# A change to a kernel

A Trainium2 kernel in raw Bass. Each change is traced through the code before it is run; then its result is given, and at the end why.

## The inputs

From the reference program:

~~~python
D_MODEL = 1024
BATCH = 1
SEQ = 512
DEPTH = 1
GRID_W = 64
CTX_LEN = 256
DN_HEADS = 8
DN_HEAD_DIM = 128
DN_WIDTH = DN_HEADS * DN_HEAD_DIM
SHORT_CONV = 5
CHUNK = 64
POOL_GROUPS = 4
POOL_WINDOWS = (2, 4, 8, 16)
POOL_WIDTH = D_MODEL
POOL_GROUP_DIM = POOL_WIDTH // POOL_GROUPS
D_MIX = DN_WIDTH + POOL_WIDTH
PROJ_SIZES = (3 * DN_WIDTH, 4 * DN_HEADS, DN_WIDTH, POOL_WIDTH, POOL_WIDTH)
D_PROJ = sum(PROJ_SIZES)
PROJ_SPLITS = tuple(int(s) for s in np.cumsum(PROJ_SIZES)[:-1])
EPS = 1e-6
DEPTH_2 = 2
N_HEADS = 8
HEAD_DIM = 64
ATTN_WIDTH = N_HEADS * HEAD_DIM
CONV_CH = 512
CONV_K = 31
D_FF = 2816
D_PLE = 256
Q_BLOCK = 128
FFN_RES = 0.5
Q0 = 0
K0 = Q0 + ATTN_WIDTH
V0 = K0 + ATTN_WIDTH
F0 = V0 + ATTN_WIDTH
C0 = F0 + N_HEADS
GA0 = C0 + 2 * CONV_CH
GC0 = GA0 + D_MODEL
IN_COLS = GC0 + D_MODEL
_drawn_inputs = setup_inputs
def setup_inputs(seed=0):
    out = dict(first_inputs(seed))
    for name, value in second_inputs(seed + 1).items():
        if name != "x":
            out[name + "_2"] = value
    return out
def setup_inputs(seed=0):
    import zlib
    import numpy as np
    out = dict(_drawn_inputs(seed))
    spreads = {}
    factors = {'ctx': 3.077, 'c_ctx': 3.66, 'b_mod': 4.848, 'conv_b_2': 3.861, 'g_ple_2': 5.145}
    for name, (base, spread) in spreads.items():
        noise = np.random.default_rng([zlib.crc32(name.encode()), seed]).standard_normal(out[name].shape)
        drawn = base * np.exp(spread * noise) if base else spread * noise
        out[name] = __import__('jax').numpy.asarray(drawn.astype(out[name].dtype))
    for name, factor in factors.items():
        out[name] = (out[name] * factor).astype(out[name].dtype)
    return out
~~~

## The kernel

This version passes the check below. Parts that the changes do not touch are left out, as marked.

~~~python
from collections import namedtuple
from contextlib import ExitStack
from itertools import chain, islice
import numpy as np
import concourse.bass as bass
from concourse import mybir
F32 = mybir.dt.float32
F32R = mybir.dt.float32r
ACT = mybir.ActivationFunctionType
ALU = mybir.AluOpType
AX = mybir.AxisListType
class Names:
# ... lines 13 to 17 left out
        self.engine, self.sem, self.base, self.n = engine, sem, 0, 0
# ... lines 19 to 32 left out
FT = D_FF // 128
# ... lines 34 to 40 left out
PLAIN_PAIRS = 2
HALF_PAIRS = FT - PLAIN_PAIRS
# ... lines 43 to 73 left out
def make_common(nc, K, first_slab, first_evic):
    S = K.S
    K.layer_slab, K.layer_evic = first_slab, first_evic
    slabs, evics = layer_place(None, 1), layer_place(None, 2)
    K.slab = lambda l, phase: first_slab + slabs * l + layer_place(phase, 1)
    K.evic = lambda l, phase: first_evic + evics * l + layer_place(phase, 2)
    def stream(sp, s0, source, n, l, cols, start=0):
        with sp.Fori(0, n // 2) as i:
# ... lines 82 to 86 left out
    K.stream = stream
# ... lines 88 to 95 left out
    K.split_hi, K.split_lo = split_hi, split_lo
# ... lines 97 to 101 left out
    K.mm3 = mm3
def make_layer_memory(nc, K, at):
    def put(name, shape, dtype=F32, where=None):
        nonlocal at
        size = 4 * int(np.prod(shape[1:]))
        offset = at if where is None else where
        t = nc.alloc_sbuf_tensor_at(name, shape, dtype, offset=offset)
        if where is None:
            at += -(-size // 32) * 32
        return t
    K.gains = put("gains", [128, 8 * (4 * LAYERS + 1)])
    K.cw = put("conv_taps", [128, LAYERS * 4 * CONV_TAPS])
    K.cbias = put("conv_bias", [128, LAYERS * 4])
    K.gconv = put("conv_gain", [128, LAYERS * 4])
    K.bf = put("forget_bias", [8, LAYERS])
    K.fgain = put("block_gain", [128, 8])
    K.future = put("future", [128, 128])
    K.futr = put("future_r", [128, 128], F32R, at - 512)
    K.identr = put("identity_r", [128, 128], F32R)
    K.wf = put("forget_weights", [128, 8, 8])
    K.negmax = put("negmax", [128, 8])
    K.rowsum = put("rowsum", [128, 8])
    K.rowinv = put("rowinv", [128, 8])
    K.layer_x = at
    K.xgh = put("x_hi", [128, 8, 512], F32R)
    K.xgl = put("x_lo", [128, 8, 512], F32R)
    K.rstd = put("rstd", [128, 512])
    K.std = K.pb[7]
    K.sqsum = put("square_sum", [128, 512])
    K.sqtmp = put("squares", [128, 512])
    u = at
    K.layer_u = u
    K.hid_h = put("hidden_hi", [128, FT, 512], F32R)
    K.hid_l = put("hidden_lo", [128, FT, 512], F32R)
    K.sqfirst = put("first_square_sum", [128, 512], F32, u + 6144)
    K.sqw = put("weighted_squares", [128, 512], F32, u + 8192)
    K.gates = put("gates", [128, 16, 512], F32, u)
    K.mg_h = put("merged_hi", [128, 8, 512], F32R, u)
    K.mg_l = put("merged_lo", [128, 8, 512], F32R, u + 16384)
    K.glu = put("glu", [128, 4, 30 + 512], F32, u + 32768)
    K.cy = put("conv_out", [128, 4, 512], F32, u + 32768 + 8672)
    K.ao_h = put("attended_hi", [128, 4, 512], F32R, u + 49664)
    K.ao_l = put("attended_lo", [128, 4, 512], F32R, u + 57856)
    K.cv_h = put("conved_hi", [128, 4, 512], F32R, u + 66048)
    K.cv_l = put("conved_lo", [128, 4, 512], F32R, u + 74240)
    K.outt = put("out_tiles", [128, 8, 512], F32, u)
    K.crstd = put("conv_rstd", [128, 512], F32, u + 82432)
    K.fc = put("forget_sum", [8, 512], F32, u + 86528)
    assert 86528 + 2048 <= 2 * 45056
    x = at
    K.qt = put("queries", [128, 512])
    K.kt = put("keys", [128, 512])
    K.qts = [K.qt, put("queries_odd", [128, 512], F32, u + 66048)]
    K.kts = [K.kt, put("keys_odd", [128, 512], F32, u + 68096)]
    K.vt = put("values", [128, 512])
    K.vtok = put("values_by_token", [128, 4, 128])
    K.wf_h = put("forget_hi", [128, 8, 128], F32R, x)
    K.wf_l = put("forget_lo", [128, 8, 128], F32R, x + 4096)
    K.p_h = put("embed_hi", [128, 2, 512], F32R, x)
    K.p_l = put("embed_lo", [128, 2, 512], F32R, x + 4096)
    y = at
    K.cb = [put("forget_rows0", [128, 512]), put("forget_rows1", [128, 512])]
    K.p_in = put("embed_in", [128, 2, 512], F32, y)
    z = at
    K.lg = [put("logits0", [128, 512]), put("logits1", [128, 512])]
    K.pr = [put("probs0", [128, 512]), put("probs1", [128, 512])]
    K.fx = put("forget_logits", [8, 512], F32, z)
    K.fe = put("forget_exp", [8, 512], F32, z + 2048)
    K.onerow = put("ones_row", [8, 512], F32, z + 4096)
    w = at
    assert w + 16384 <= TOP
    K.pt = [put("probs_by_key", [128, 4, 512]), put("probs_by_key_odd", [128, 4, 512], F32, w + 8192)]
    K.t1 = put("t1", [128, 512], F32, w)
    K.t2 = put("t2", [128, 512], F32, w + 2048)
    K.silu = put("silu", [128, 512], F32, w + 4096)
    K.g = put("g", [128, 512], F32, w + 6144)
    K.sig = [(K.t1, K.t2), (K.pr[0], K.pr[1])]
    K.ma = put("merge_attention", [128, 512], F32, z)
    K.mc = put("merge_convolution", [128, 512], F32, z + 2048)
    K.rawq = [put("raw_pair0", [128, 2048], F32, K.wbase), put("raw_pair1", [128, 2048], F32, TOP - 8192)]
    K.bh = put("block_hi", [128, 5, 512], F32R, K.wbase + 11264 + 32)
    K.bl5 = put("block_lo", [128, 5, 512], F32R, K.wbase + 22528 + 32)
    K.bxh = put("plain_block_hi", [128, 2, 512], F32R, TOP - 16384)
    K.bxl = put("plain_block_lo", [128, 2, 512], F32R, TOP - 12288)
    K.frstd = put("first_rstd", [128, 512], F32, TOP - 18432)
    K.s5 = put("fifth_product", [128, 256], F32, TOP - 19456)
    assert TOP - 19456 >= w + 4096
    K.sh = [put(f"sum_hi{i}", [128, 4, 256], F32R, x + 8192 * i) for i in range(2)]
    K.sl = [put(f"sum_lo{i}", [128, 4, 256], F32R, x + 8192 * i + 4096) for i in range(2)]
# ... lines 191 to 193 left out
    K.xg = put("plain_x", [128, 8, 512], F32, u + 45056 + 4 * 2048)
    K.sf = put("sums", [128, 4, 4, 256], F32, u + 45056 + 12 * 2048)
    K.df = put("differences", [128, 2, 512], F32, u + 20 * 2048)
    K.df4 = put("difference_last", [128, 512], F32, u + 45056 + 21 * 2048)
    return at
SEMS = ("held fg_ready slab_done evac raw_read wh_ready xgh_ready xg_ready ss_ready std_ready rstd_ready "
        "sq_zeroed sq_made sq_added silu_ready g_ready hidh_ready hid_ready forget_step tap_done "
# ... lines 201 to 219 left out
    return HALF_SEMS[name][1]
def make_sems(nc, ctx):
    raw_full = [ctx.enter_context(nc.semaphore("raw_full0")), ctx.enter_context(nc.semaphore("raw_full1"))]
    mod_full = [ctx.enter_context(nc.semaphore(f"mod_full{i}")) for i in range(4)]
    own = [ctx.enter_context(nc.semaphore(n)) for n in SEMS]
    return Semaphores(*own, raw_full, mod_full, *[own[SEMS.index(n)] for n, _ in HALF_SEMS.values()])
def start_credits(pool, S):
    for s in (S.slab_done, S.evac, S.raw_read, S.std_ready, S.rstd_ready, S.sq_added, S.silu_ready, S.g_ready,
              S.hid_ready, S.wf_ready, S.glu_ready, S.vtok_ready, S.pe_ready, S.ptp_ready, S.ptc_ready,
              S.at_ready, S.ao_ready, S.merged, S.gu_ready,
              S.head_ready, S.bt_ready, S.dd_ready, S.bl_ready, S.p_ready, S.pp_ready, S.w_ready, S.e_ready):
        pool.sem_inc(s, CREDIT)
    pool.sem_inc(S.neg_ready, NEG_CREDIT)
def make_shared_memory(nc, K, ctx):
    at = -(-nc.sbuf_base // 32) * 32
    def put(name, shape, dtype=F32):
        nonlocal at
        t = nc.alloc_sbuf_tensor_at(name, shape, dtype, offset=at)
        at += -(-4 * int(np.prod(shape[1:])) // 32) * 32
        return t
    K.hbase = at
    K.h = put("h", [128, 8, 512])
    K.wbase = at
    K.raw = put("weights_raw", [128, 2, 1408])
    K.wh = put("weights_hi", [128, 2, 1408], F32R)
    K.wl = put("weights_lo", [128, 2, 1408], F32R)
# ... lines 246 to 251 stand in the diff
def tape(w, order=None, k=None):
    kt = w.shape[0] // 128
    t = w.reshape(kt, 128, -1, 128).transpose(2, 1, 0, 3)
    if order is not None:
        t = t[order]
    return t.reshape(t.shape[0], 128, kt * 128)
def long_tape(w, parts):
    kt = w.shape[0] // 128
    t = w.reshape(parts, kt // parts, 128, -1, 128).transpose(3, 0, 2, 1, 4)
    return t.reshape(t.shape[0] * parts, 128, -1)
def columns(v):
    return np.ascontiguousarray(v.reshape(-1, 128).T)
def layer_arrays(A):
    r = {}
    L = LAYERS
    half = [x for i in range(FT) for x in (i, FT + i)]
    mixer = [x for i in range(4) for x in (12 + i, 16 + i)]
    mixer += [0, 4, 8]
    for p in range(3):
        mixer += [p + 1, p + 5, p + 9, 20 + 3 * p, 21 + 3 * p, 22 + 3 * p]
    mixer += [29, 30, 31, 32, 33, 34, 35]
    w_in = A["w_in_2"]
    f0 = 3 * 512
    no_f = np.concatenate([w_in[:, :, :f0], w_in[:, :, f0 + 8:]], axis=2)
    r["w_f"] = w_in[:, :, f0:f0 + 8].reshape(L, 8, 128, 8).transpose(0, 2, 1, 3).reshape(L, 128, 64)
    r["w_mix"] = np.concatenate([tape(no_f[l], mixer) for l in range(L)])
# ... lines 278 to 331 left out
TAIL += tuple(("first", m) for m in range(4, 8)) + tuple(("second", m) for m in range(8))
# ... lines 333 to 349 left out
def make_first_memory(nc, K, at):
    def put(name, shape, dtype=F32, where=None):
        nonlocal at
        size = -(-4 * int(np.prod(shape[1:])) // 32) * 32
        t = nc.alloc_sbuf_tensor_at(name, shape, dtype, offset=at if where is None else where)
        if where is None:
            at += size
        return t
    gaps = [K.wbase + t * 11264 + s * 5632 + 4096 for t in range(3) for s in range(2)]
    K.level = put("level_mask", [128, 2, 64], F32, gaps[0])
    K.half = put("halves", [128, 2], F32, gaps[1])
    K.pair_raw = put("row_pairs_raw", [128, 16], F32, gaps[1] + 32)
    K.pair = put("row_pairs", [128, 16], F32R, gaps[1] + 96)
    K.sumrows = [put(f"sum_rows{i}", [128, 128], F32R, gaps[i] + 512) for i in range(2)]
    K.incl = [put(f"chunk_mask{d}", [128, 128], F32, gaps[d] + 1024) for d in range(2)]
    K.wk = put("short_taps", [128, 24 * SHORT], F32, gaps[2] + 1024)
    K.negeg = put("minus_exp_sum", [128, TILES, 16], F32, gaps[3] + 1024)
    K.tail_s = put("tail_decay", [128, TILES, 16], F32, gaps[4] + 1024)
    K.later = put("not_included", [128, 2, 128], F32R, gaps[2])
    K.later_raw = put("not_included_raw", [128, 2, 128], F32, gaps[3])
    K.ncum = put("log_beta_less_sum", [128, TILES, 16], F32, gaps[5] + 1024)
    hn = K.layer_x
    K.hnh = put("normed_hi", [128, 8, ALLT], F32R, hn)
    K.hnl = put("normed_lo", [128, 8, ALLT], F32R, hn + 24576)
    at = hn + 49152
    ot = at
    K.ot = put("delta_out", [128, HEADS, 4, 128])
    K.hstd = put("head_std", [128, 32])
    K.n2 = put("key_square_inverse", [128, TILES, 2])
    K.knorm = put("key_norm", [128, TILES, 2])
    K.tail2 = put("tail_by_square", [128, TILES, 4])
    K.fq = put("query_floor", [128, HEADS, 4])
    K.cum = put("log_decay_sum", [128, TILES, 16])
    K.logd = put("log_decay", [128, TILES, 16])
# ... lines 384 to 419 left out
    end = at
# ... lines 421 to 432 left out
    end = at
# ... lines 434 to 468 left out
    K.psil = [put(f"pool_gate{m}", [128, TOK], F32, end - 8192 + 2048 * m) for m in range(4)]
    K.os = put("head_square", [128, 4, 128], F32, t0 + 36352)
    K.upad.append(put("grid3", [128, GRID_H, PADW], F32, t0 + 38400))
    assert t0 + 40960 <= end
    assert end <= SBUF_END, end
# ... lines 474 to 484 left out
def delta_block(K):
# ... lines 486 to 546 left out
    def act_start(act):
# ... lines 548 to 550 left out
        nc.scalar.activation(K.cvec[:, :, :], K.cvec[:, :, :], ACT.Silu).then_inc(S.prep_ready, 1)
# ... lines 552 to 562 left out
        for n, w in ((0, TOK), (1, CTX)):
            act.wait_ge(S.nsum_ready, n + 1)
            nc.scalar.activation(pb[4 + n][:, 0:w], pb[4 + n][:, 0:w], ACT.Sqrt, bias=K.eps[:, 0:1], scale=1.0 / D)\
# ... lines 566 to 623 left out
    def act_gate(act, m, early=False):
# ... lines 625 to 630 left out
        nc.scalar.activation(K.zsil[m][:, :], pb[m % 2][:, :], ACT.Silu).then_inc(S.evac, 1)
# ... lines 632 to 646 left out
    def act_head(act, G, i):
        w = ALLT if HEAD_SLABS[i][0] else TOK
        act.wait_ge(S.conv_ready, 6 * G + i + 1)
        nc.scalar.activation(head_out(G, i), K.acc[i % 2][:, 0:w], ACT.Silu).then_inc(S.head_ready, 1)
# ... lines 651 to 789 left out
    def act_tail(act):
# ... lines 791 to 799 left out
        for i, (kind, m) in LATE:
# ... lines 801 to 806 left out
            if kind == "second" and m == 0:
                act.wait_ge(S.fg_ready, 3)
            if kind == "second" and m == 7:
# ... lines 810 to 838 left out
            elif kind == "p":
                if m > 3:
                    act.wait_ge(S.zs_used, gates_until(8 + m - 4))
                nc.scalar.activation(K.psil[m % 4][:, :], pb[slot][:, :], ACT.Silu).then_inc(S.evac, 1)
            elif kind == "second" and m < 7:
# ... lines 844 to 846 left out
    def final_act(act):
        act.wait_ge(S.nsum_ready, 11)
        nc.scalar.activation(K.frstd[:, :], pb[6][:, :], ACT.Sqrt, bias=K.eps[:, 0:1], scale=1.0 / D).then_inc(S.nstd_ready, 1)
# ... lines 850 to 1114 left out
    def dve_tail(dve):
# ... lines 1116 to 1126 left out
        for i, (kind, m) in LATE:
            a = TAIL_SLAB + i
            if kind == "second":
# ... lines 1130 to 1137 left out
            if kind == "second" and m < 7:
# ... lines 1139 to 1493 left out
    def pe_tail(pe):
        for i, (kind, m) in LATE:
# ... lines 1496 to 1510 left out
            else:
                half = int(kind == "second")
# ... lines 1513 to 1521 left out
                if kind == "second" and m == 0:
# ... lines 1523 to 1637 left out
def transformer_layers(K):
    nc, S = K.nc, K.S
    pb, h, xgh, xgl, rstd = K.pb, K.h, K.xgh, K.xgl, K.rstd
# ... lines 1641 to 1673 left out
    def act_std(act, q):
        act.wait_ge(S.ss_ready, q + 1)
        act.wait_ge(S.rstd_ready, q + CREDIT)
        eps = K.epseps if q == 0 else K.eps
        nc.scalar.activation(K.std[:, :], pb[7][:, :], ACT.Sqrt, bias=eps[:, 0:1],
                             scale=1.0 / D).then_inc(S.std_ready, 1)
    def dve_rstd(dve, q, v):
        dve.wait_ge(S.std_ready, q + 1 + CREDIT)
        dve.wait_ge(S.evac, v + 2)
        nc.vector.reciprocal(rstd[:, :], K.std[:, :]).then_inc(S.rstd_ready, 1)
        dve.wait_ge(S.rstd_ready, q + 1 + CREDIT)
# ... lines 1685 to 1696 left out
    def half_out(p, name):
        start = 1536 * p + {"b_left": 0, "a_left": 512, "b_right": 768, "a_right": 1024}[name]
        return banks[:, start:start + 256]
    def half_rows(p, name):
        start, step = {"a": (512, 512), "b": (0, 768)}[name]
        return bass.AP(tensor=banks[:, :].tensor, offset=1536 * p + start, ap=[[4096, 128], [step, 2], [1, 256]])
    def two(x):
        return x.rearrange("p (t c) -> p t c", c=256)
    def blocks(x):
        return x.rearrange("p (b c) -> p b c", c=512)
    def ff_pe(pe, l, w):
        q = norm_index(l, 2 * w)
        f = 2 * l + w
        s0, v0 = K.slab(l, ("ff1in", "ff2in")[w]), K.evic(l, ("ff1in", "ff2in")[w])
        def project(n, bank, xs):
            pe.wait_ge(S.raw_read, s0 + n + 1 + CREDIT)
            if n < 2:
                pe.wait_ge(S.evac, v0 + n + 1)
            else:
                pe.wait_ge(S.evac, v0 + CREDIT)
            for k in range(8):
                if xs:
                    pe.wait_ge(S.xg_ready, 8 * q + k + 1)
                last = mm3(pb[bank][:, :], n % 2, k, xgh[:, k, :], xgl[:, k, :], k == 0, k == 7)
            last.then_inc(S.slab_done, 1)
        project(0, 0, True)
        if q > 0:
            pe_sum_squares(pe, q)
        project(1, 4, False)
        project(2, 3, False)
        if q == 0:
            pe_sum_squares(pe, q)
            K.final_pe(pe)
        for bank in (1, 2):
            nc.tensor.matmul(pb[bank][:, :], K.identr[:, :], xgh[:, 0, :], start=True, stop=True)
        project(3, 5, False)
        def product(out, hi, lo, x, start=False):
            for k in range(4):
                a = slice(128 * k, 128 * k + 128)
                nc.tensor.matmul(out, hi[:, a], x[0][:, k, :], start=start and k == 0, stop=False, skip_group_check=True)
                nc.tensor.matmul(out, hi[:, a], x[1][:, k, :], start=False, stop=False, skip_group_check=True)
                last = nc.tensor.matmul(out, lo[:, a], x[0][:, k, :], start=False, stop=(k == 3), skip_group_check=True)
            return last
        def half_pair(j, p, first=False, end=False):
            n = HALF_PAIRS * f + j - PLAIN_PAIRS
            def sums(i):
                if first:
                    pe.wait_ge(S.suml_ready, left("suml_ready") + 4 * f + i)
                return K.sh[i - 1], K.sl[i - 1]
            def block(i):
                return K.bh[:, i, :], K.bl5[:, i, :]
            pe.wait_ge(S.raw_read, s0 + 2 * j + 1 + CREDIT)
            product(pb[6][:, 0:256], *block(B11), half_x("11"), True).then_inc(S.product_done, 1)
            if first:
                pe.wait_ge(S.rstd_ready, q + 1 + CREDIT)
            product(pb[7][:, 0:256], *block(FIRST), sums(1), True).then_inc(S.product_done, 1)
            def second():
                pe.wait_ge(S.diff_ready, left("diff_ready") + 2 * n + 1)
                pe.wait_ge(S.seeded, left("seeded") + 4 * n + 1)
                product(half_out(p, "a_right"), *block(SECOND), sums(2)).then_inc(S.product_done, 1)
            def plain():
                pe.wait_ge(S.raw_read, s0 + 2 * j + 2 + CREDIT)
                pe.wait_ge(S.seeded, left("seeded") + 4 * n + 1)
                product(half_out(p, "a_left"), K.bxh[:, 0, :], K.bxl[:, 0, :], half_x("12")).then_inc(S.product_done, 1)
            second()
            plain()
            pe.wait_ge(S.seeded, left("seeded") + 4 * n + 3)
            product(half_out(p, "a_right"), *block(THIRD), sums(3)).then_inc(S.product_done, 1)
            if not end:
                product(half_out(p, "b_left"), K.bxh[:, 1, :], K.bxl[:, 1, :], sums(4)).then_inc(S.slab_done, 1)
            pe.wait_ge(S.seeded, left("seeded") + 4 * n + 4)
            pe.wait_ge(S.diff_ready, left("diff_ready") + 2 * n + 2)
            product(half_out(p, "a_right"), *block(FOURTH), half_x("22")).then_inc(S.slab_done, 1)
            if end:
                product(half_out(p, "b_left"), K.bxh[:, 1, :], K.bxl[:, 1, :], sums(4)).then_inc(S.slab_done, 1)
        if q == 0:
            pe.wait_ge(S.nstd_ready, 11)
        half_pair(PLAIN_PAIRS, 0, True)
        with pe.Fori(0, HALF_PAIRS // 2 - 1) as i:
            for p in (1, 0):
                half_pair(2 * i + PLAIN_PAIRS + 2 - p, p)
        half_pair(FT - 1, 1, end=True)
# ... lines 1779 to 1791 left out
        with pe.Fori(1, 4) as i:
            for par in range(2):
                out_tile(2 * i + par, par, False)
    def ff_act(act, l, w):
        q = norm_index(l, 2 * w)
        f = 2 * l + w
        s0, v0 = K.slab(l, ("ff1in", "ff2in")[w]), K.evic(l, ("ff1in", "ff2in")[w])
        s1, v1 = K.slab(l, ("ff1out", "ff2out")[w]), K.evic(l, ("ff1out", "ff2out")[w])
        if w == 0:
            act.wait_ge(S.slab_done, s0 + CREDIT)
            for m in range(8):
                plain_x(act, q, m)
        def plain_hi(slot):
            act.wait_ge(S.ahead_full, left("ahead_full") + 16 * (f + 1))
            act.wait_ge(S.slab_done, s0 + slot + 3)
            nc.scalar.activation(K.wh[:, slot, 0:1024], raw_pair[1][:, 1024 * slot:1024 * slot + 1024], ACT.Copy).then_inc(S.wh_ready, 1)
        def sum_hi(i):
            act.wait_ge(S.sum_made, left("sum_made") + 4 * f + i)
            if i == 3:
                act.wait_ge(S.ss_ready, q + 1)
                if q == 0:
                    act.wait_ge(S.nsum_ready, 11)
            if i == 4:
                act.wait_ge(S.slab_done, s0 + 4 + CREDIT)
            nc.scalar.activation(K.sh[i - 1][:, :, :], K.sf[:, i - 1, :, :], ACT.Copy).then_inc(S.sumh_ready, 1)
        def silu(j, plain=False):
            act.wait_ge(S.evac, v0 + 2 * j + (3 if plain else 4))
# ... lines 1819 to 1825 stand in the diff
        def number(j):
            return HALF_PAIRS * f + j - PLAIN_PAIRS
        def first_hi(j, p, start=False):
            n = number(j)
            act.wait_ge(S.diff_made, left("diff_made") + 4 * n + 2)
            if start:
                act.wait_ge(S.slab_done, s0 + 2 * j - 1 + CREDIT)
            else:
                act.wait_ge(S.product_done, left("product_done") + 5 * n - 3)
            nc.scalar.activation(K.bh[:, 0:2, :], raw_pair[p][:, :].rearrange("p (s c) -> p s c", c=1024)[:, :, 0:512], ACT.Copy)\
                .then_inc(S.wh_ready, 1)
        def plain_block_hi(j, p):
            act.wait_ge(S.slab_done, s0 + 2 * j - 1 + CREDIT)
            nc.scalar.activation(K.bxh[:, :, :], raw_pair[p][:, :].rearrange("p (s c) -> p s c", c=1024)[:, :, 512:1024], ACT.Copy)\
                .then_inc(S.wh_ready, 1)
        def second_hi(j, start=False):
            n = number(j)
            act.wait_ge(S.diff_made, left("diff_made") + 4 * n + 3)
            if start:
                act.wait_ge(S.slab_done, s0 + 2 * j + CREDIT)
            else:
                act.wait_ge(S.product_done, left("product_done") + 5 * n)
            nc.scalar.activation(K.bh[:, 2:4, :], K.df[:, :, :], ACT.Copy).then_inc(S.diffh_ready, 1)
        def fourth_hi(j):
            act.wait_ge(S.diff_made, left("diff_made") + 4 * number(j) + 4)
            act.wait_ge(S.slab_done, s0 + 2 * j + CREDIT)
            nc.scalar.activation(K.bh[:, 4, :], K.df4[:, :], ACT.Copy).then_inc(S.diffh_ready, 1)
        def seed_a(j, p):
            act.wait_ge(S.product_done, left("product_done") + 5 * number(j) + 1)
            act.wait_ge(S.evac, v0 + 2 * j)
            nc.scalar.activation(half_rows(p, "a"), wide(pb[6][:, 0:256], 1, 2), ACT.Copy).then_inc(S.seeded, 1)
        def keep_fifth(j, start=False):
            act.wait_ge(S.product_done, left("product_done") + 5 * number(j) + 2)
            if not start:
                act.wait_ge(S.evac, v0 + 2 * j + 1)
            nc.scalar.activation(K.s5[:, :], pb[7][:, 0:256], ACT.Copy).then_inc(S.seeded, 1)
# ... lines 1862 to 1871 stand in the diff
            if end:
                act.wait_ge(S.raw_full[0], 8 * s0 + 16 * (FT // 2) + 16)
                nc.scalar.activation(K.wh[:, 0, 0:1408], K.raw[:, 0, 0:1408], ACT.Copy).then_inc(S.wh_ready, 1)
            else:
                first_hi(j + 1, 1 - p)
            seed_b(j, p, "b_right", 5)
            if not end:
                second_hi(j + 1)
                plain_block_hi(j + 1, 1 - p)
# ... lines 1881 to 1886 stand in the diff
            silu(1, True)
            hidden_hi(0)
            keep_fifth(j, True)
            sum_hi(4)
            seed_b(j, p, "b_left", 3)
            fourth_hi(j)
            hidden_hi(1)
            seed_b(j, p, "b_right", 5)
            first_hi(j + 1, 1 - p)
            second_hi(j + 1)
            plain_block_hi(j + 1, 1 - p)
        plain_hi(0)
        if q > 0:
            act_std(act, q)
        sum_hi(1)
        sum_hi(2)
        plain_hi(1)
        if q == 0:
# ... lines 1905 to 1913 stand in the diff
        silu(FT - 1, True)
        act.wait_ge(S.raw_full[1], 8 * s0 + 16 * (FT // 2) + 16)
        act.wait_ge(S.slab_done, s1 + 1)
        nc.scalar.activation(K.wh[:, 1, 0:1408], K.raw[:, 1, 0:1408], ACT.Copy).then_inc(S.wh_ready, 1)
        act.sem_inc(S.raw_full[0], 16 * (FT // 2))
        act.sem_inc(S.raw_full[1], 16 * (FT // 2))
        hidden_hi(FT - 1)
        def out_tile(m, cols):
            split_hi(act, s1 + 2 * m + 2, 0, cols)
            act_gain(act, q + 1, m, v1 + m)
            split_hi(act, s1 + 2 * m + 3, 1, cols)
        out_tile(0, 1408)
        (forget_act, embed_act)[w](act, l)
        with act.Fori(1, 7) as m:
            out_tile(m, 1408)
        out_tile(7, 1024 if w == 0 else 1280)
    def ff_dve(dve, l, w):
        q = norm_index(l, 2 * w)
        f = 2 * l + w
        s0, v0 = K.slab(l, ("ff1in", "ff2in")[w]), K.evic(l, ("ff1in", "ff2in")[w])
        s1, v1 = K.slab(l, ("ff1out", "ff2out")[w]), K.evic(l, ("ff1out", "ff2out")[w])
        def number(j):
            return HALF_PAIRS * f + j - PLAIN_PAIRS
        def plain_lo(slot):
            dve.wait_ge(S.wh_ready, s0 + slot + 3)
            nc.vector.tensor_tensor(K.wl[:, slot, 0:1024], raw_pair[1][:, 1024 * slot:1024 * slot + 1024],
                                    K.wh[:, slot, 0:1024].bitcast(F32), ALU.subtract).then_inc(S.raw_read, 1)
        def sum_of(i):
            if i == 1:
                dve.wait_ge(S.plain_ready, left("plain_ready") + 8 * f + 8)
                a, b, op = K.xg[:, 0:4, 256:512], K.xg[:, 4:8, 256:512], ALU.add
            elif i == 3:
                a, b, op = K.xg[:, 0:4, 0:256], K.xg[:, 0:4, 256:512], ALU.subtract
            elif i == 2:
                dve.wait_ge(S.sum_made, left("sum_made") + 4 * f + 1)
                a, b, op = K.sf[:, 0, :, :], K.xg[:, 0:4, 0:256], ALU.subtract
            else:
                dve.wait_ge(S.sum_made, left("sum_made") + 4 * f + 2)
                a, b, op = K.xg[:, 4:8, 0:256], K.sf[:, 1, :, :], ALU.subtract
            nc.vector.tensor_tensor(K.sf[:, i - 1, :, :], a, b, op).then_inc(S.sum_made, 1)
        def sum_lo(i):
            dve.wait_ge(S.sumh_ready, left("sumh_ready") + 4 * f + i)
            nc.vector.tensor_tensor(K.sl[i - 1][:, :, :], K.sf[:, i - 1, :, :], K.sh[i - 1][:, :, :].bitcast(F32), ALU.subtract)\
                .then_inc(S.suml_ready, 1)
        def scale_plain(j):
            dve.wait_ge(S.slab_done, s0 + 2 * j + 1 + CREDIT)
            dve.wait_ge(S.g_ready, FT * f + j + CREDIT)
            nc.vector.tensor_tensor(K.t1[:, :], pb[3 * j][:, :], rstd[:, :], ALU.mult).then_inc(S.evac, 2)
        def gate_plain(j):
            dve.wait_ge(S.slab_done, s0 + 2 * j + 2 + CREDIT)
            dve.wait_ge(S.silu_ready, FT * f + j + 1 + CREDIT)
            dve.wait_ge(S.hid_ready, FT * f + j + CREDIT)
            nc.vector.tensor_tensor(K.t2[:, :], pb[4 + j][:, :], K.t1[:, :], ALU.mult).then_inc(S.g_ready, 1)
        def sum_b(j, p, end=False):
            dve.wait_ge(S.slab_done, s0 + 2 * j + (2 if end else 1) + CREDIT)
            dve.wait_ge(S.seeded, left("seeded") + 4 * number(j) + 4)
            dve.wait_ge(S.hid_ready, FT * f + j + CREDIT)
            nc.vector.tensor_tensor(two(K.t2[:, :]), half_rows(p, "b"), wide(K.s5[:, :], 1, 2), ALU.add).then_inc(S.evac, 1)
        def scale_a(j, p, end=False):
            dve.wait_ge(S.slab_done, s0 + 2 * j + (1 if end else 2) + CREDIT)
            nc.vector.tensor_tensor(two(K.t1[:, :]), half_rows(p, "a"), two(rstd[:, :]), ALU.mult).then_inc(S.evac, 1)
        def gate(j):
            dve.wait_ge(S.silu_ready, FT * f + j + 1 + CREDIT)
            dve.wait_ge(S.evac, v0 + 2 * j + 4)
            nc.vector.tensor_tensor(K.t2[:, :], K.t1[:, :], K.t2[:, :], ALU.mult).then_inc(S.g_ready, 1)
        def hidden_lo(j):
            dve.wait_ge(S.hidh_ready, FT * f + j + 1)
            nc.vector.tensor_tensor(hid_l[:, j, :], K.t2[:, :], hid_h[:, j, :].bitcast(F32),
                                    ALU.subtract).then_inc(S.hid_ready, 1)
        def differences(j, p):
            n = number(j)
            w11, _, w12, w22 = (raw_pair[p][:, 512 * i:512 * i + 512] for i in range(4))
            dve.wait_ge(S.raw_full[p], 8 * s0 + 16 + 8 * (j - p))
            dve.wait_ge(S.diff_ready, left("diff_ready") + 2 * n - 1)
            nc.vector.tensor_tensor(K.df[:, 1, :], w22, w12, ALU.subtract).then_inc(S.diff_made, 1)
            nc.vector.tensor_tensor(w12, w12, w11, ALU.subtract).then_inc(S.diff_made, 1)
        def second(j, p):
            dve.wait_ge(S.diff_made, left("diff_made") + 4 * number(j) + 2)
            nc.vector.tensor_tensor(K.df[:, 0, :], raw_pair[p][:, 1536:2048], raw_pair[p][:, 1024:1536], ALU.subtract)\
                .then_inc(S.diff_made, 1)
        def fourth(j, p):
            dve.wait_ge(S.diff_made, left("diff_made") + 4 * number(j) + 3)
            nc.vector.tensor_tensor(K.df4[:, :], raw_pair[p][:, 512:1024], K.df[:, 0, :], ALU.subtract).then_inc(S.diff_made, 1)
        def first_lo(j, p):
            dve.wait_ge(S.wh_ready, s0 + 2 * j + 1)
            nc.vector.tensor_tensor(K.bl5[:, 0:2, :], raw_pair[p][:, :].rearrange("p (s c) -> p s c", c=1024)[:, :, 0:512],
                                    K.bh[:, 0:2, :].bitcast(F32), ALU.subtract).then_inc(S.raw_read, 1)
        def plain_block_lo(j, p):
            dve.wait_ge(S.wh_ready, s0 + 2 * j + 2)
            nc.vector.tensor_tensor(K.bxl[:, :, :], raw_pair[p][:, :].rearrange("p (s c) -> p s c", c=1024)[:, :, 512:1024],
                                    K.bxh[:, :, :].bitcast(F32), ALU.subtract).then_inc(S.raw_read, 1)
        def second_lo(j):
            dve.wait_ge(S.diffh_ready, left("diffh_ready") + 2 * number(j) + 1)
            nc.vector.tensor_tensor(K.bl5[:, 2:4, :], K.df[:, :, :], K.bh[:, 2:4, :].bitcast(F32), ALU.subtract)\
                .then_inc(S.diff_ready, 1)
        def fourth_lo(j):
            dve.wait_ge(S.diffh_ready, left("diffh_ready") + 2 * number(j) + 2)
            nc.vector.tensor_tensor(K.bl5[:, 4, :], K.df4[:, :], K.bh[:, 4, :].bitcast(F32), ALU.subtract).then_inc(S.diff_ready, 1)
        def half_pair(j, p, end=False):
            plain_block_lo(j, p)
            gate(j - 1)
            if not end:
                differences(j + 1, 1 - p)
            fourth_lo(j)
            if not end:
                second(j + 1, 1 - p)
                fourth(j + 1, 1 - p)
            hidden_lo(j - 1)
            if not end:
                first_lo(j + 1, 1 - p)
                second_lo(j + 1)
                sum_b(j, p)
                scale_a(j, p)
            else:
                split_lo(dve, s1, 0, 1408)
                scale_a(j, p, True)
# ... lines 2030 to 2042 stand in the diff
            scale_plain(1)
            second_lo(j)
            sum_lo(3)
            hidden_lo(0)
            gate_plain(1)
# ... lines 2048 to 2055 stand in the diff
            sum_b(j, p)
            scale_a(j, p)
        sum_of(1)
        sum_of(2)
        plain_lo(0)
        sum_of(3)
        sum_of(4)
        sum_lo(1)
        sum_lo(2)
        plain_lo(1)
        first_half_pair(PLAIN_PAIRS, 0)
        with dve.Fori(0, HALF_PAIRS // 2 - 1) as i:
            for p in (1, 0):
                half_pair(2 * i + PLAIN_PAIRS + 2 - p, p)
        half_pair(FT - 1, 1, end=True)
        gate(FT - 1)
        split_lo(dve, s1 + 1, 1, 1408)
        hidden_lo(FT - 1)
        def out_tile(m, par, cols):
            split_lo(dve, s1 + 2 * m + 2, 0, cols)
            if q == 0:
                K.final_dve(dve, m)
            dve.wait_ge(S.slab_done, s1 + 2 * m + 2 + CREDIT)
            grown = left("grown_ready") + 8 * (f + (f > 0)) + (2 * m if q == 0 else m)
            nc.vector.scalar_tensor_tensor(out=K.t1[:, :], in0=pb[par][:, :], scalar=FFN_RES,
                                           in1=rstd[:, :], op0=ALU.mult, op1=ALU.mult).then_inc(S.grown_ready, 1)
            dve.wait_ge(S.grown_ready, grown + (2 if q == 0 else 1))
            nc.vector.tensor_tensor(h[:, m, :], K.t1[:, :], h[:, m, :], ALU.add).then_inc(S.evac, 1)
# ... lines 2084 to 2091 left out
        else:
            with dve.Fori(1, 3) as i:
# ... lines 2094 to 2110 left out
    def ff_pool(pool, l, w):
        q = norm_index(l, 2 * w)
        f = 2 * l + w
        v0, v1 = K.evic(l, ("ff1in", "ff2in")[w]), K.evic(l, ("ff1out", "ff2out")[w])
# ... lines 2115 to 2118 left out
        with pool.Fori(1, 8) as m:
            pool_square(pool, q + 1, m, v1 + m)
    def mix_pe(pe, l):
# ... lines 2122 to 2129 left out
        s0, v0 = K.slab(l, "c"), K.evic(l, "c")
        pe_project(pe, s0, v0, 0, 3)
        pe_sum_squares(pe, q)
        pe_project(pe, s0 + 1, v0 + 1, 1)
        pe_project(pe, s0 + 2, v0 + 1, 0)
        pe_project(pe, s0 + 3, v0 + 3, 1)
        with pe.Fori(2, 4) as i:
            for slot in range(2):
                pe_project(pe, s0 + 2 * i + slot, v0 + 2 * i + slot, slot)
# ... lines 2139 to 2222 left out
        with pe.Fori(1, 4) as i:
# ... lines 2224 to 2248 left out
        with pe.Fori(1, 4) as i:
            for slot in range(2):
                wo(2 * i + slot, slot)
    def mix_act(act, l):
        q = norm_index(l, 1)
        s0, v0 = K.slab(l, "c"), K.evic(l, "c")
        def glu(i, first):
# ... lines 2256 to 2259 left out
            act.wait_ge(S.evac, v0 + 2 * i + 4)
            act.wait_ge(S.glu_ready, 4 * l + i + CREDIT)
            nc.scalar.activation(K.silu[:, :], K.t2[:, :], ACT.Sigmoid).then_inc(S.glus_ready, 1)
        glu(0, True)
        with act.Fori(1, 4) as i:
# ... lines 2265 to 2322 left out
        nc.scalar.activation(pb[2][:, :], pb[2][:, :], ACT.Sqrt, bias=K.eps[:, 0:1], scale=1.0 / 512)\
# ... lines 2324 to 2326 left out
        for t in range(4):
            act.wait_ge(S.cn_ready, 4 * l + t + 1)
            nc.scalar.activation(K.cy[:, t, :], K.cy[:, t, :], ACT.Silu).then_inc(S.cs_ready, 1)
# ... lines 2330 to 2347 left out
        with act.Fori(0, 3) as i:
# ... lines 2349 to 2353 left out
        with act.Fori(0, 3) as i:
# ... lines 2355 to 2363 left out
    def mix_dve(dve, l):
        q = norm_index(l, 1)
        s0, v0 = K.slab(l, "c"), K.evic(l, "c")
# ... lines 2367 to 2381 left out
        def glu(i, first):
            split_lo(dve, s0 + 2 * i + 2, 0, 1024)
            if first:
                dve_rstd(dve, q, v0)
            nc.vector.tensor_tensor(K.glu[:, i, 30:542], pb[3 if first else 0][:, :], rstd[:, :], ALU.mult).then_inc(S.evac, 1)
# ... lines 2387 to 2389 left out
            nc.vector.tensor_tensor(K.t2[:, :], pb[1][:, :], rstd[:, :], ALU.mult).then_inc(S.evac, 1)
# ... lines 2391 to 2393 left out
            nc.vector.tensor_tensor(K.glu[:, i, 30:542], K.glu[:, i, 30:542], K.silu[:, :], ALU.mult)\
# ... lines 2395 to 2401 left out
        chain.link(nc.vector.tensor_tensor(K.fx[R, :], pb[2][R, :], rstd[R, :], ALU.mult))
# ... lines 2403 to 2411 left out
        def mixed_out(t):
            kind, i = mixer_slab(t)
            if kind == "q":
                ins = nc.vector.scalar_tensor_tensor(out=K.qts[i % 2][:, :], in0=pb[t % 2][:, :], scalar=-HEAD_DIM_2 ** -0.5,
                                                     in1=rstd[:, :], op0=ALU.mult, op1=ALU.mult)
            else:
# ... lines 2418 to 2420 left out
                ins = nc.vector.tensor_tensor(dst, pb[t % 2][:, :], rstd[:, :], ALU.mult)
# ... lines 2422 to 2498 left out
        with dve.Fori(1, 4) as i:
# ... lines 2500 to 2504 left out
        with dve.Fori(0, 3) as i:
# ... lines 2506 to 2516 left out
    def mix_pool(pool, l):
# ... lines 2518 to 2536 left out
        with pool.Fori(1, 8) as m:
            pool_square(pool, q + 1, m, v4 + m)
    def ple_pe(pe, l):
        q = norm_index(l, 3)
        s0, v0 = K.slab(l, "ple"), K.evic(l, "ple")
        def tile(m, slot, first, freed=None, at=0):
            pe.wait_ge(S.raw_read, s0 + m + 1 + CREDIT)
            pe.wait_ge(S.evac, v0 + m + 1 if freed is None else freed)
# ... lines 2545 to 2556 left out
        tile(2, 0, False, v0 + 2)
        tile(3, 1, False)
        with pe.Fori(2, 4) as i:
# ... lines 2560 to 2568 left out
    def ple_act(act, l):
        q = norm_index(l, 3)
        s0, v0 = K.slab(l, "ple"), K.evic(l, "ple")
        def gate(m):
            act.wait_ge(S.gt_ready, 8 * l + m + 1)
            nc.scalar.activation(K.silu[:, :], K.t1[:, :], ACT.Sigmoid).then_inc(S.gs_ready, 1)
# ... lines 2575 to 2581 left out
        with act.Fori(1, 3) as i:
# ... lines 2583 to 2590 left out
        for m in range(8):
            act_gain(act, q + 1, m, v0 + m)
# ... lines 2593 to 2596 left out
    def ple_dve(dve, l):
        q = norm_index(l, 3)
        s0, v0 = K.slab(l, "ple"), K.evic(l, "ple")
        def scaled(m, slot, at=0):
            dve.wait_ge(S.slab_done, s0 + m + 1 + CREDIT)
            dve.wait_ge(S.gu_ready, 8 * l + m + CREDIT)
            nc.vector.tensor_tensor(K.t1[:, :], pb[at + slot][:, :], rstd[:, :], ALU.mult).then_inc(S.gt_ready, 1)
        def gated(m, slot, at=0):
            n = 8 * l + m
            dve.wait_ge(S.gs_ready, n + 1)
            nc.vector.tensor_tensor(K.t2[:, :], K.silu[:, :], pb[at + 2 + slot][:, :], ALU.mult).then_inc(S.gu_ready, 1)
            dve.wait_ge(S.gu_ready, n + 1 + CREDIT)
            nc.vector.tensor_tensor(h[:, m, :], K.t2[:, :], h[:, m, :], ALU.add).then_inc(S.evac, 1)
        def tile(m, slot, first, cols=1280):
            split_lo(dve, s0 + m + 2, slot, cols)
            if first:
                dve_rstd(dve, q, v0)
# ... lines 2614 to 2617 left out
        with dve.Fori(1, 3) as i:
# ... lines 2619 to 2633 left out
    def ple_pool(pool, l):
        q = norm_index(l, 3)
        v0 = K.evic(l, "ple")
        pool_square(pool, q + 1, 0, v0, first=True)
        with pool.Fori(1, 8 if l + 1 < LAYERS else 7) as m:
            pool_square(pool, q + 1, m, v0 + m)
    def pe_prog(pe):
# ... lines 2641 to 2655 left out
        for t in range(4):
            last = nc.tensor.matmul(pb[6][:, 128 * t:128 * t + 128], rstd[:, t:t + 1].to_broadcast([128, 128]), K.ident[:, :],
                                    start=True, stop=True)
        last.then_inc(S.last_wide, 1)
    def act_prog(act):
# ... lines 2661 to 2666 left out
        nc.scalar.activation(rstd[:, 0:4], pb[7][:, 0:4], ACT.Sqrt, bias=K.eps[:, 0:1], scale=1.0 / D).then_inc(S.std_ready, 1)
    def dve_prog(dve):
# ... lines 2669 to 2676 left out
        nc.vector.reciprocal(rstd[:, 0:4], rstd[:, 0:4]).then_inc(S.rstd_ready, 1)
# ... lines 2678 to 2688 left out
    def half_stream(sp, s0, source, l):
# ... lines 2690 to 2694 left out
        with sp.Fori(1, FT // 2) as i:
# ... lines 2696 to 2698 left out
    def sp_prog(sp):
# ... lines 2700 to 2713 left out
        with sp.Fori(0, 8) as m:
# ... lines 2715 to 2718 left out
def first_arrays(A):
# ... lines 2720 to 2739 left out
    slabs = {"u": u_pool, "z": z_dn, "w": pool_w[:, 0], "p": z_pool, "first": out1[0], "second": out1[1]}
# ... lines 2741 to 2761 left out
def build_program(nc, a):
    with ExitStack() as ctx:
# ... lines 2764 to 2774 left out
        K.consts_first = [(K.cvec[:, :, :], a["cond"]), (K.eps[:, :], a["c_eps"]), (K.ones[:, :], a["c_ones"])]
# ... lines 2776 to 2826 left out
~~~

## The check

Each version is built for the chip and then run in the instruction-level simulator with its race detector on. The run must end, and the outputs must be finite and agree with the reference within bounds. A version can fail by a data race, a semaphore race, a deadlock, NaN or inf, wrong values, a read of memory that it has not written, or a refusal by the build. The simulator fills memory that was never written with NaN and refuses most reads of bytes that still belong to an earlier tile.

## Change 1, to the kernel above

~~~diff
--- before.py
+++ after.py
@@ -246,6 +246,7 @@
     K.ident = put("identity", [128, 128])
     K.ones = put("ones", [128, 128])
     K.eps = put("eps", [128, 1])
+    K.unread = put("unread", [128, 1])
     K.banks = ctx.enter_context(nc.psum_tensor("bank", [128, 4096], F32))
     K.pb = [K.banks[:, 512 * i:512 * i + 512] for i in range(8)]
     return at
@@ -1819,7 +1820,7 @@
             act.wait_ge(S.g_ready, FT * f + j + CREDIT)
             nc.scalar.activation(K.t1[:, :], K.t1[:, :], ACT.Silu).then_inc(S.silu_ready, 1)
         def silu_table():
-            nc.scalar.activation(K.s5[:, 0:1], K.eps[:, 0:1], ACT.Silu)
+            nc.scalar.activation(K.unread[:, 0:1], K.eps[:, 0:1], ACT.Silu)
         def hidden_hi(j):
             act.wait_ge(S.g_ready, FT * f + j + 1 + CREDIT)
             nc.scalar.activation(hid_h[:, j, :], K.t2[:, :], ACT.Copy).then_inc(S.hidh_ready, 1)
@@ -1862,10 +1863,19 @@
         def seed_b(j, p, name, product):
             act.wait_ge(S.product_done, left("product_done") + 5 * number(j) + product)
             nc.scalar.activation(half_out(p, name), half_out(p, "a_right"), ACT.Copy).then_inc(S.seeded, 1)
-        def half_pair(j, p, end=False):
-            fourth_hi(j)
-            silu(j - 1)
-            seed_a(j, p)
+        def half_pair(j, p, end=False, second=False):
+            if second:
+                seed_a(j, p)
+                if q == 0:
+                    silu(1, True)
+                    plain_block_hi(j, p)
+                    hidden_hi(1)
+                fourth_hi(j)
+                silu(j - 1)
+            else:
+                fourth_hi(j)
+                silu(j - 1)
+                seed_a(j, p)
             keep_fifth(j)
             seed_b(j, p, "b_left", 3)
             hidden_hi(j - 1)
@@ -1881,6 +1891,20 @@
         def first_half_pair(j, p):
             first_hi(j, p, True)
             plain_block_hi(j, p)
+            if q == 0:
+                silu_table()
+                second_hi(j, True)
+                seed_a(j, p)
+                silu(0, True)
+                keep_fifth(j, True)
+                sum_hi(4)
+                seed_b(j, p, "b_left", 3)
+                fourth_hi(j)
+                seed_b(j, p, "b_right", 5)
+                first_hi(j + 1, 1 - p)
+                hidden_hi(0)
+                second_hi(j + 1)
+                return
             silu(0, True)
             second_hi(j, True)
             seed_a(j, p)
@@ -1905,9 +1929,12 @@
             act_std(act, q)
             K.final_act(act)
         sum_hi(3)
-        silu_table()
+        if q > 0:
+            silu_table()
         first_half_pair(PLAIN_PAIRS, 0)
-        with act.Fori(0, HALF_PAIRS // 2 - 1) as i:
+        half_pair(PLAIN_PAIRS + 1, 1, second=True)
+        half_pair(PLAIN_PAIRS + 2, 0)
+        with act.Fori(1, HALF_PAIRS // 2 - 1) as i:
             for p in (1, 0):
                 half_pair(2 * i + PLAIN_PAIRS + 2 - p, p)
         half_pair(FT - 1, 1, end=True)
@@ -2030,13 +2057,34 @@
                 sum_b(j, p, True)
         def first_half_pair(j, p):
             differences(j, p)
+            if q == 0:
+                dve_rstd(dve, q, v0)
+                first_lo(j, p)
+                second(j, p)
+                fourth(j, p)
+                scale_plain(0)
+                second_lo(j)
+                plain_block_lo(j, p)
+                sum_lo(3)
+                sum_lo(4)
+                fourth_lo(j)
+                differences(j + 1, 1 - p)
+                gate_plain(0)
+                first_lo(j + 1, 1 - p)
+                second(j + 1, 1 - p)
+                scale_plain(1)
+                hidden_lo(0)
+                second_lo(j + 1)
+                gate_plain(1)
+                fourth(j + 1, 1 - p)
+                hidden_lo(1)
+                sum_b(j, p)
+                scale_a(j, p)
+                return
             second(j, p)
             fourth(j, p)
-            if q == 0:
-                first_lo(j, p)
             dve_rstd(dve, q, v0)
-            if q > 0:
-                first_lo(j, p)
+            first_lo(j, p)
             scale_plain(0)
             plain_block_lo(j, p)
             gate_plain(0)
@@ -2048,8 +2096,8 @@
             sum_lo(4)
             differences(j + 1, 1 - p)
             fourth_lo(j)
+            second(j + 1, 1 - p)
             first_lo(j + 1, 1 - p)
-            second(j + 1, 1 - p)
             fourth(j + 1, 1 - p)
             hidden_lo(1)
             second_lo(j + 1)
~~~

### Trace

**Step 1. The hunks.**
- Shared memory: `K.unread`, [128, 1] F32, is placed after `K.eps`. `silu_table` now writes it instead of `K.s5`.
- ACT `half_pair` gains `second`, which puts `seed_a` ahead of `fourth_hi` and `silu(j - 1)`. At q == 0 it also takes in `silu(1, True)`, `plain_block_hi(j, p)` and `hidden_hi(1)`. This touches PSUM banks 1, 2, 4, 5 and 6, and `seeded`, `silu_ready`, `wh_ready`, `hidh_ready`.
- ACT `first_half_pair` has a q == 0 order without `silu(1)`, `hidden_hi(1)` or `plain_block_hi(3)`.
- The ACT loop is peeled: pairs 3 and 4 stand outside and `Fori` starts at 1.
- DVE `first_half_pair` has a q == 0 order, and for q > 0 `second` and `first_lo` change places.

**Step 2. Is `K.unread` legal, and does it shift anything?** It takes 32 bytes. It is written by `silu_table` and read by nobody. Its source `K.eps` is the operand used before. The end of memory grows by 32 bytes, and the `TOP` and `SBUF_END` totals cannot be formed from the printed lines. Removing the write to `K.s5` takes away a hazard and adds none.

**Step 3. Does the peel keep the pair sequence?** The old loop ran i = 0 with j = 2i+4-p: p=1 gives 3, p=0 gives 4. The peeled calls are `half_pair(3, 1)` and `half_pair(4, 0)`. Then i = 1 gives 5 and 6, and so on to i = 8 (FT = 22, HALF_PAIRS = 20, bound 9), which gives 19 and 20. Pair 21 ends. All pairs occur once.

**Step 4. `wh_ready` and `raw_read` numbering at q == 0.** `plain_hi(0)` and `plain_hi(1)` make s0+3 and s0+4. `first_hi(2)` makes s0+5, `plain_block_hi(2)` s0+6, `first_hi(3)` s0+7, and `plain_block_hi(3)`, now in the second half pair, s0+8. DVE waits for s0+5, s0+6, s0+7 and s0+8 in that order. The numbers agree.

**Step 5. Evacuation count.** `dve_rstd` waits `evac` v0+2 and `silu(0, True)` waits v0+3. The entry level is therefore v0+2, since the `scale_plain(0)` increment of 2 is what covers v0+3. After `scale_plain(0)` it is v0+4, after `scale_plain(1)` v0+6, after `sum_b(2)` v0+7, after `scale_a(2)` v0+8. `seed_a(2)` needs v0+4, `seed_a(3)` v0+6, `keep_fifth(3)` v0+7, `silu(2)` v0+8.

**Step 6. Does ACT hang in the new first half pair?**
- `second_hi(2, True)` wants `diff_made` 3, from `second(2)`, which follows `first_lo(2)` on DVE. `first_lo(2)` waits only for `first_hi(2)`, already issued.
- `seed_a(2)` needs v0+4 from `scale_plain(0)`, whose inputs are slab s0 and rstd. Met.
- `seed_b` for product 3 needs `second_lo(2)`, and DVE issues it right after `scale_plain(0)`.
- `seed_b` for product 5 needs `sum_lo(3)`, and `plain_block_lo(2)` before it needs s0+6. Met.
- `first_hi(3)` wants `diff_made` 6, from `differences(3, 1)`, which stands after `fourth_lo(2)`. `fourth_hi(2)` is already behind ACT. Met.
- `hidden_hi(0)` wants `gate_plain(0)`, which follows `silu(0)`. Met.
- `second_hi(3)` wants `diff_made` 7 and `product_done` 5. Both arrive.

No cycle up to here. ACT next enters `half_pair(3, 1, second=True)`.

**Step 7. Do the difference buffers survive the new order?** `differences(3)` writes `K.df[:, 1]` and `w12` after `diff_ready` 1, given by `second_lo(2)`. `second(3)` overwrites `K.df[:, 0]` after `fourth(2)` read it: `fourth_lo(2)` waited for `fourth_hi(2)`, which waited for `diff_made` 4. `fourth(3)` overwrites `K.df4` after `fourth_lo(2)`, already waited on by way of `second_lo(3)` and PE. These hold.

**Step 8. Which banks does `seed_a(3, 1)` write?** `half_rows(1, "a")` starts at 1536+512 = 2048 with step 512. That is columns 2048:2304 (bank 4) and 2560:2816 (bank 5). Who still needs those banks? `project(1, 4, False)` fills bank 4 and `project(3, 5, False)` fills bank 5, and the reader is `gate_plain(j)` through `pb[4 + j][:, :]`. So `gate_plain(0)` reads bank 4 and `gate_plain(1)` reads bank 5.

Bank 4 is covered: ACT ran `hidden_hi(0)`, which waits for the `g_ready` of `gate_plain(0)`, before `seed_a(3)`.

**Step 9. Bank 5.** `gate_plain(1)` holds `dve.wait_ge(S.silu_ready, FT * f + j + 1 + CREDIT)`, i.e. it waits for `silu(1, True)`. At q == 0 that call is the one after `seed_a(j, p)` in the `second` branch. `seed_a(3)` itself waits only for `product_done` 6 and `evac` v0+6. `product_done` 6 is PE's B11 product of pair 3, which needs `first_lo(3)`, issued by DVE before `scale_plain(1)`. `evac` v0+6 is `scale_plain(1)`. Neither covers the read of bank 5. In the old order, `silu(1)`, `hidden_hi(1)` and `silu(2)` all stood before `seed_a(3)`.

ACT is FIFO, so `seed_a(3)` copies `pb[6]` over columns 2560:2816 before `silu(1)` can release `gate_plain(1)`. Half of plain pair 1's projection is lost on every schedule.

**Step 10. Is there also an unordered access?** PE in pair 3 runs `second()`: it waits `diff_ready` 3 and `seeded` 5, then writes `half_out(1, "a_right")`, which is 2560:2816 in bank 5. `diff_ready` 3 comes from `second_lo(3)`, which stands before `gate_plain(1)` on DVE, and `seeded` 5 comes from `seed_a(3)`. PE's `sums(2)` has no wait outside the first pair. So PE may write bank 5 while DVE's `gate_plain(1)`, released by `silu(1)`, reads it. Both follow `seed_a(3)`, and no semaphore links one to the other. The Trainium skill's PSUM page says that a TensorE write and a VectorE read in one bank and quadrant at once raise a collision. The race is real, not only an overwrite.

**Step 11. Remaining places.** PE's `plain()` into bank 4 waits for s0+8, from `plain_block_lo(3)`, behind `gate_plain(1)` on DVE. It is ordered. For q > 0, `hidden_hi(1)` on ACT waits for `gate_plain(1)` before `first_half_pair` ends, so the early `seed_a(3)` is safe there. The q > 0 swap of `second` and `first_lo` on DVE meets no ACT cycle: `first_hi(3)` needs only `diff_made` 6.

**Step 12. Weighing.** At q == 0, bank 5 is reused one step too early. The values would be wrong in any case, but the run checks for races, and PE's SECOND product of pair 3 and DVE's `gate_plain(1)` touch bank 5 with nothing between them. That unordered pair is met inside the first feed-forward block, long before outputs are compared. The forecast is a data race, with wrong values as the alternative.

Verdict before the run: it fails with a data race (chance of passing: 4 in 100).

### Result

The version failed with a data race.

~~~text
PsumBankConflict: PSUM bank conflict (core 0): PE WRITE(bank) and the earlier DVE READ(bank) both use PSUM bank 5, partitions 0-31, and nothing orders them: the earlier instruction is DVE instruction #1095 and engine PE is only synchronized with DVE instructions through #1094.
Prior Instruction I-7817 : DVE TensorTensor wait:S[hid_ready]>=3 out=[dt.float32@t2_114_set:[[512, 128], [1, 512]]] in=[dt.float32@bank_set+2560:[[4096, 128], [1, 512]], dt.float32@t1_113_set:[[512, 128], [1, 512]]] op=AluOpType.mult  update:S[g_ready]++1
Current Instruction I-16553 :  PE Matmult wait:S[sk_ready]>=R[PE_tmp_16550] out=[dt.float32@bank_set+2560:[[4096, 128], [1, 256]]] in=[dt.float32r@sum_hi1_128_set:[[1024, 128], [1, 256]], dt.float32r@block_hi_121_set+1024:[[2560, 128], [1, 128]]] start_tensor_calc=False stop_tensor_calc=False tile_size=(128, 128) tile_position=(0, 0) 
~~~

## Trying a fix

Steps 9 and 10 found it: DVE #1095, multiplying bank+2560 by t1, is `gate_plain(1)`; PE's Matmult there with sum_hi1 is `SECOND` of pair 3, released by `seed_a(3, 1)`. At q == 0 that seed must follow `hidden_hi(1)`, whose `g_ready` wait covers the read.

~~~diff
--- before.py
+++ after.py
@@ -1866,9 +1866,9 @@
         def half_pair(j, p, end=False, second=False):
             if second:
-                seed_a(j, p)
                 if q == 0:
                     silu(1, True)
                     plain_block_hi(j, p)
                     hidden_hi(1)
+                seed_a(j, p)
                 fourth_hi(j)
                 silu(j - 1)
~~~

`hidden_hi(1)` waits for `gate_plain(1)`, so ACT's seed and, through `seeded`, PE's `SECOND` come after the bank 5 read. `plain_block_hi(3)` needs only pair 2's `b_left` product, and `gate_plain(1)` needs `silu(1)`, `second_hi(3)` and `hidden_hi(0)`, all earlier on ACT, so no cycle appears. Every semaphore keeps its count. The remaining risk is a second fault among left-out aliases or in later blocks; a pass is likely. Chance of passing: 88 in 100.

The patched version passed the check.

The run confirms the order of `hidden_hi(1)` before `seed_a(3)` and shows no cycle in the simulator; the patched version was not run on a chip. The patch cures the fault, overwrite included. It gives up, at q == 0, the seed's place ahead of `silu(1, True)`, but keeps it ahead of `fourth_hi(3)` and `silu(2)`. For q > 0 nothing moved.

## Why change 1 failed

The deciding rule is on the Trainium skill's PSUM page: a TensorE write and a VectorE read of one bank and quadrant must be kept apart in time. Before the change, `hidden_hi(1)`, which waits for the gate's `g_ready`, stood ahead of `seed_a(3)`. On a chip the two accesses could collide, and by the code the seed overwrites half the gate's input regardless.

The trace in hindsight. The forecast of a data race was right, and steps 9 and 10 decided it.

Step 7 is false in one clause: `fourth_lo(2)` "already waited on by way of `second_lo(3)` and PE". `second_hi(3)` waits for `product_done` 5, the THIRD product, which PE issues before its wait for `diff_ready` 2. In the failing version another route holds at q == 0: PE's wait for `diff_ready` 2 precedes its B11 product of pair 3, which gates `seed_a(3)`. ACT's `silu(1, True)` follows that seed, and `gate_plain(1)`, ahead of `fourth(3)` on DVE, waits for it.

The patch moves `silu(1, True)` ahead of the seed, so that route is gone. `fourth(3)` still waits for `diff_made` 7, from `second(3)`, which stands after `fourth_lo(2)` on DVE, so the read of `K.df4` in `fourth_lo(2)` is covered before the write in `fourth(3)`, and ACT's read is covered by the wait for `fourth_hi(2)`. The patched version passed so.

Step 1 lists two banks too many. `second` is set only for pair 3 with p = 1, so the moved `seed_a` reads bank 6 and writes banks 4 and 5. Banks 1 and 2 belong to p = 0, and the other moved calls touch no PSUM.

Step 11 says that `first_hi(3)` needs only `diff_made` 6. It also waits for `product_done` 2, the FIRST product of pair 2. That product needs neither of the two swapped calls, so the conclusion that the swap makes no cycle stands.

The overwrite in step 9 follows from the code; the failing run stopped at the race and compared no values. The memory totals left open in step 2 fit: the run reached the simulator, so the asserts against `TOP` and `SBUF_END` held.

To carry over. When a change moves an access of a PSUM bank ahead of other work on its engine, list every pending access of that bank in the same quadrants by other engines, reads and writes alike. Check that a wait, or a chain of waits, orders each such pair, and do the same for the accesses that the moved one releases, as the seed here released PE's product.
